# A change to a kernel

A Trainium2 kernel in raw Bass. Each change is traced through the code before it is run; then its result is given, and at the end why.

## The inputs

From the reference program:

~~~python
D_MODEL = 1024
BATCH = 1
SEQ = 256
DEPTH = 2
ATT_HEADS = 4
ATT_HEAD_DIM = 64
ATT_WIDTH = ATT_HEADS * ATT_HEAD_DIM
DILATED_PATTERNS = ((128, 1), (512, 4), (2048, 16))
POOL_WINDOWS = (2, 4, 8, 16)
POOL_GROUP_DIM = 64
POOL_WIDTH = len(POOL_WINDOWS) * POOL_GROUP_DIM
DN_HEADS = 4
DN_HEAD_DIM = 128
DN_WIDTH = DN_HEADS * DN_HEAD_DIM
DN_CONV = 4
DN_CHUNK = 64
MIX_WIDTH = ATT_WIDTH + POOL_WIDTH + DN_WIDTH
IN_SPLITS = (ATT_WIDTH, ATT_WIDTH, ATT_WIDTH, POOL_WIDTH,
             DN_WIDTH, DN_WIDTH, DN_WIDTH, DN_WIDTH, DN_HEADS, DN_HEADS)
IN_WIDTH = sum(IN_SPLITS)
D_FF = 2816
ROPE_THETA = 10000.0
EPS = 1e-6
kernel_name = "hybrid_dilated_pool_deltanet_macaron"
_drawn_inputs = setup_inputs
def setup_inputs(seed: int = 0) -> dict:
    key = jax.random.key(seed)
    ks = jax.random.split(key, 24)
    nrm = lambda kk, shape, fan_in: jax.random.normal(kk, shape, jnp.float32) * (fan_in ** -0.5)
    gain = lambda kk, shape: 1.0 + 0.05 * jax.random.normal(kk, shape, jnp.float32)
    L = DEPTH
    x = jax.random.normal(ks[0], (BATCH, SEQ, D_MODEL), jnp.float32)
    positions = jnp.broadcast_to(jnp.arange(SEQ, dtype=jnp.int32), (BATCH, SEQ))
    dt = jnp.exp(jax.random.uniform(ks[12], (L, DN_HEADS), jnp.float32,
                                    math.log(1e-3), math.log(1e-1)))
    dt_bias = dt + jnp.log(-jnp.expm1(-dt))
    a_log = jnp.log(jax.random.uniform(ks[11], (L, DN_HEADS), jnp.float32, 1.0, 16.0))
    return {
        "x": x,
        "positions": positions,
        "ffn1_norm": gain(ks[1], (L, D_MODEL)),
        "ffn1_w_gate": nrm(ks[2], (L, D_MODEL, D_FF), D_MODEL),
        "ffn1_w_up": nrm(ks[3], (L, D_MODEL, D_FF), D_MODEL),
        "ffn1_w_down": nrm(ks[4], (L, D_FF, D_MODEL), D_FF),
        "mix_norm": gain(ks[5], (L, D_MODEL)),
        "w_in": nrm(ks[6], (L, D_MODEL, IN_WIDTH), D_MODEL),
        "pool_w": nrm(ks[7], (L, len(POOL_WINDOWS), POOL_GROUP_DIM, POOL_GROUP_DIM), POOL_GROUP_DIM),
        "pool_scale": gain(ks[8], (L, POOL_WIDTH)),
        "dn_conv_w": nrm(ks[9], (L, DN_CONV, 3 * DN_WIDTH), DN_CONV),
        "dn_a_log": a_log,
        "dn_dt_bias": dt_bias,
        "dn_out_norm": gain(ks[13], (L, DN_HEAD_DIM)),
        "w_out": nrm(ks[14], (L, MIX_WIDTH, D_MODEL), MIX_WIDTH),
        "ffn2_norm": gain(ks[15], (L, D_MODEL)),
        "ffn2_w_gate": nrm(ks[16], (L, D_MODEL, D_FF), D_MODEL),
        "ffn2_w_up": nrm(ks[17], (L, D_MODEL, D_FF), D_MODEL),
        "ffn2_w_down": nrm(ks[18], (L, D_FF, D_MODEL), D_FF),
        "final_norm": gain(ks[19], (D_MODEL,)),
    }
def setup_inputs(seed=0):
    import zlib
    import numpy as np
    out = dict(_drawn_inputs(seed))
    spreads = {}
    factors = {}
    for name, (base, spread) in spreads.items():
        noise = np.random.default_rng([zlib.crc32(name.encode()), seed]).standard_normal(out[name].shape)
        drawn = base * np.exp(spread * noise) if base else spread * noise
        out[name] = jnp.asarray(drawn.astype(out[name].dtype))
    for name, factor in factors.items():
        out[name] = (out[name] * factor).astype(out[name].dtype)
    return out
~~~

## The kernel

This version passes the check below. Parts that the changes do not touch are left out, as marked.

~~~python
import math
from contextlib import ExitStack
import numpy as np
import concourse.bass as bass
from concourse import mybir
F32 = mybir.dt.float32
F32R = mybir.dt.float32r
I32 = mybir.dt.int32
ALU = mybir.AluOpType
ACT = mybir.ActivationFunctionType
AX = mybir.AxisListType
P = 128
D_MODEL = 1024
SEQ = 256
# ... lines 15 to 17 left out
HALVES = SEQ // P
KT = D_MODEL // P
# ... lines 20 to 25 left out
    layer, n = layer + n // 3, n % 3
# ... lines 27 to 34 left out
DN_HEADS = 4
DN_SCALE = 128 ** -0.5
TAPS = 4
UNITS = HALVES * DN_HEADS
# ... lines 39 to 41 left out
SLOTS = 6
OUT_PIECES = KT
OUT_ORDER = (2, 3, 0, 1, 4, 5, 6, 7)
POS_GATES, POS_QK, POS_V, POS_Z, POS_LATE, FIRST_OUT = 6, 7, 15, 19, 23, 25
ATT_EARLY = 6
ATT_BANKS = (0, 1, 2, 0, 1, 2, 2, 3)
MIX_SLOTS = [0, 1, 3, 4, 2, 5] * 3 + [0, 1, 3, 4, 2, 0, 1] + [5, 3, 4, 2, 0, 1, 5, 2]
MIX_PIECES = len(MIX_SLOTS)
assert MIX_PIECES == FIRST_OUT + OUT_PIECES
FFN_PIECES = 3 * TILES
LAYER_PIECES = 2 * FFN_PIECES + MIX_PIECES
MIX_BASE = FFN_PIECES
# ... lines 54 to 60 left out
def mix_occupant(i):
    for q in range(i - 1, -1, -1):
        if MIX_SLOTS[q] == MIX_SLOTS[i]:
            return q
# ... lines 65 to 75 stand in the diff
C_FIRST = C_ONES + P
# ... lines 77 to 83 stand in the diff
C_END = C_GATE + 2 * DN_HEADS
R_CONV = 0
# ... lines 86 to 88 left out
def constants():
    c = np.zeros((P, C_END), np.float32)
    r, k = np.arange(P)[:, None], np.arange(P)[None, :]
# ... lines 92 to 99 stand in the diff
        c[:, C_LEVEL + n * EVEN:C_LEVEL + (n + 1) * EVEN] = full.reshape(P, -1, 2, s)[:, :, 0, :].reshape(P, EVEN)
    c[:, C_GATE:C_GATE + GATES] = r % GATES == np.arange(GATES)[None, :]
    c[:, C_ONES:C_ONES + P] = 1.0
    for n, away in enumerate((0, P, 0)):
        d = away + r - k
        count = np.zeros_like(d)
# ... lines 106 to 111 left out
        at = C_POOL + g * (SEQ + P)
# ... lines 113 to 119 left out
    def __init__(self, sem, per_layer, start=0):
        self.sem, self.per_layer, self.start = sem, per_layer, start
    def at(self, layer, n):
        return self.sem, layer * self.per_layer + n + self.start
def build(nc, x, positions, ffn1_norm, ffn1_w_gate, ffn1_w_up, ffn1_w_down, mix_norm, w_in, pool_w,
# ... lines 125 to 127 left out
    with ctx:
        def sb(name, shape, dt=F32):
            return ctx.enter_context(nc.sbuf_tensor(name, shape, dt))
        def signal(name, per_layer=0, start=0):
            return Signal(ctx.enter_context(nc.semaphore(name)), per_layer, start)
        cst = sb("cst", [P, C_END])
        xr = sb("xr", [P, HALVES, D_MODEL])
        X = sb("X", [P, KT, 2, SEQ], F32R)
        Xh, Xl = X[:, :, 0, :], X[:, :, 1, :]
        raw = sb("raw", [P, SLOTS, D_MODEL])
        Wh = sb("Wh", [P, SLOTS, D_MODEL], F32R)
        Wl = sb("Wl", [P, SLOTS, D_MODEL], F32R)
# ... lines 140 to 171 left out
        dec = sb("dec", [P, UNITS, P])
        grow = sb("grow", [P, UNITS, P])
        arena_at = nc.sbuf_base
        arena = sb("arena", [P, 4 * UNITS * P])
        four = nc.alloc_sbuf_tensor_at("four", [P, 4, UNITS, P], F32, offset=arena_at)
        X0 = nc.alloc_sbuf_tensor_at("X0", [P, KT, 2, SEQ], F32R, offset=arena_at)
# ... lines 178 to 185 stand in the diff
        kT = sb("kT", [P, 2, SEQ])
        pr = sb("pr", [P, 2, 3 * P])
# ... lines 188 to 207 left out
        bank = [ctx.enter_context(nc.psum_tensor(f"bank{i}", [P, NW], F32)) for i in range(8)]
# ... lines 209 to 237 left out
        hi_cast = signal("hi_cast", LAYER_PIECES)
# ... lines 239 to 256 left out
        xs_hi = signal("xs_hi", 4)
        xs_lo = signal("xs_lo", 4)
# ... lines 259 to 277 left out
        proj = signal("proj", 16)
# ... lines 279 to 288 left out
        gates_proj = signal("gates_proj", 1)
# ... lines 290 to 300 left out
        diff_done = signal("diff_done", 2)
# ... lines 302 to 304 left out
        lt_seen = signal("lt_seen", 2)
        at_done = signal("at_done", 4)
# ... lines 307 to 314 stand in the diff
        pm_done = signal("pm_done", 2 * N_LEVELS)
        dd_done = signal("dd_done", 2 * N_LEVELS)
        dt_done = signal("dt_done", 2 * len(LEVELS))
        dt_edge = signal("dt_edge", 4)
# ... lines 319 to 345 left out
        att_in = signal("att_in", 8)
# ... lines 347 to 369 left out
        def cols(ap, layer, first, width=P):
            return ap[layer, :, bass.ds(first, width)].rearrange("(k p) c -> p k c", p=P)
        def piece(t, s):
            return t[:, s, :].rearrange("p (k c) -> p k c", k=KT)
        block = ctx.enter_context(nc.Block())
        @block.sync
        def _(sp):
            for c in range(HALVES):
                sp.dma_start(xr[:, c, :], x[0, c * P:(c + 1) * P, :]).then_inc(x_in[c].sem, 16)
            def load(layer, index, s, src, dst):
                sp.wait_ge(*lo_cast.at(layer, index - SLOTS + 1))
                sp.dma_start(dst, src).then_inc(landed[s].sem, 16)
# ... lines 382 to 388 left out
            def load_ffn(layer, f):
                if f == 1:
                    gate, up, down = FFN[f]
                    for s in (3, 4, 0, 1, 5, 2):
                        t, j = divmod(s, 3)
                        last = max(i for i in range(MIX_PIECES) if MIX_SLOTS[i] == s)
                        sp.wait_ge(*lo_cast.at(layer, MIX_BASE + last + 1))
                        src = (cols(gate, layer, t * P), cols(up, layer, t * P), down[layer, t * P:(t + 1) * P, :])[j]
                        sp.dma_start(raw[:, s, :] if j == 2 else piece(raw, s), src).then_inc(landed[s].sem, 16)
# ... lines 398 to 405 left out
            for layer in range(DEPTH):
                load_ffn(layer, 0)
                for i in range(MIX_PIECES):
                    s, q = MIX_SLOTS[i], mix_occupant(i)
                    sp.wait_ge(*lo_cast.at(layer, MIX_BASE + q + 1 if q >= 0
                                           else FFN_BASE[0] + FFN_PIECES - SLOTS + s + 1))
                    if i < FIRST_OUT:
# ... lines 413 to 417 left out
                        src = cols(w_in, layer, first, width)
                        dst = raw[:, s, 0:KT * width].rearrange("p (k c) -> p k c", k=KT)
                    else:
                        k = OUT_ORDER[i - FIRST_OUT]
                        src, dst = w_out[layer, k * P:(k + 1) * P, :], raw[:, s, :]
                    sp.dma_start(dst, src).then_inc(landed[s].sem, 16)
# ... lines 424 to 433 left out
        def _(pool):
# ... lines 435 to 497 left out
            pool.dma_start(cst[:, C_FIRST:], consts[:, C_FIRST:]).then_inc(masks_in.sem, 16)
            for layer in range(DEPTH):
                ffn(layer, 0)
                for p in range(KT // 2):
                    b = slice(2 * p, 2 * p + 2)
                    pool.wait_ge(*xs_hi.at(layer, p + 1))
                    nc.gpsimd.tensor_tensor(Xl[:, b, :], xs[:, b, :], Xh[:, b, :].bitcast(F32),
                                            ALU.subtract).then_inc(xs_lo.sem, 1)
# ... lines 506 to 513 stand in the diff
                                        ALU.mult).then_inc(tri_g.sem, 1)
                for c in range(HALVES):
                    pool.wait_ge(*lt_raw.at(layer, 2 * c + 2))
                    pool.sem_inc(lt_seen.sem, 1)
                    u = LT[:, 4 * c:4 * c + 4, :]
                    nc.gpsimd.affine_select(out=u, in_=u, compare_op=ALU.not_equal, fill=one, base=0,
# ... lines 520 to 540 left out
        def _(pe):
            for s, n in ((gates_done, 2), (ups_done, 2), (downs_done, 2)):
                pe.sem_inc(s.sem, n)
            def turn_norms():
                pe.wait_ge(norms_in.sem, 16 * 3)
                norms = 3 * DEPTH * KT
                nc.tensor.transpose(bank[7][:, 0:norms], nrm_rows, cst[0:norms, C_IDENT:C_IDENT + norms]).then_inc(
                    norms_turned.sem, 1)
            def turn_params():
                pe.wait_ge(rows_in.sem, 16 * 3)
                for l in range(DEPTH):
                    nc.tensor.transpose(bank[2][:, l * P:l * P + R_END], prm_rows[:, l, :],
                                        cst[0:R_END, C_IDENT:C_IDENT + R_END]).then_inc(prm_turned.sem, 1)
            def three(outp, lh, ll, rh, rl, start, stop):
                nc.tensor.matmul(outp, lh, rh, start=start, stop=False)
                nc.tensor.matmul(outp, lh, rl, start=False, stop=False)
                return nc.tensor.matmul(outp, ll, rh, start=False, stop=stop)
            def column_piece(outp, s, ready=None):
                for k in range(KT):
                    if ready is not None and k % 2 == 0:
                        ready(k // 2)
                    m = three(outp, piece(Wh, s)[:, k, :], piece(Wl, s)[:, k, :], Xh[:, k, :], Xl[:, k, :],
                              k == 0, k == KT - 1)
                return m
            def wide_piece(b, s, layer, index):
                pe.wait_ge(*hi_cast.at(layer, index + 1))
# ... lines 567 to 590 left out
            def first_pair(layer, f, between):
                n, T, base = 2 * f, f * TILES, FFN_BASE[f]
                def half(b, s, i, wait=False):
                    if i == 0:
                        pe.wait_ge(*hi_cast.at(layer, base + s + 1))
# ... lines 596 to 631 left out
            def att_part(layer, j, ks, ready=None):
# ... lines 633 to 635 left out
                s0, s1, t = MIX_SLOTS[pos], MIX_SLOTS[pos + 1], slice(c * P, (c + 1) * P)
                xh, xl = (X0h, X0l) if early else (Xh, Xl)
                pair = slice(s0, s1 + 1, s1 - s0)
# ... lines 639 to 646 left out
            def enter_mixer(layer):
                def ready(i):
                    block_ready(layer, 1, i)
                def split(pos):
                    pe.wait_ge(*lo_cast.at(layer, MIX_BASE + pos + 1))
# ... lines 652 to 738 left out
            def mixer(layer):
                def split(i):
                    pe.wait_ge(*lo_cast.at(layer, MIX_BASE + i + 1))
                pe.wait_ge(masks_in.sem, 16)
                enter_mixer(layer)
                for i in range(8):
                    split(POS_QK + i)
                    if i == 0:
                        pe.wait_ge(*att_read.at(layer, ATT_EARLY))
                    if i == 1:
                        pe.wait_ge(*gates_copied.at(layer, 1))
                    column_piece(bank[i][:, 0:SEQ], MIX_SLOTS[POS_QK + i],
                                 (lambda p: pe.wait_ge(*xs_lo.at(layer, p + 1))) if i == 0 else None).then_inc(proj.sem, 1)
                for h in range(2):
                    split(POS_V + h)
                    pe.wait_ge(*convd.at(layer, 2 + h))
                    column_piece(bank[1 + h][:, 0:SEQ], MIX_SLOTS[POS_V + h]).then_inc(proj.sem, 1)
# ... lines 756 to 770 left out
                for h in (2, 3):
# ... lines 772 to 778 left out
                    column_piece(bank[(5 + h) % 8][:, 0:SEQ], MIX_SLOTS[POS_V + h]).then_inc(proj.sem, 1)
                def z_piece(h):
                    split(POS_Z + h)
                    pe.wait_ge(*ln2.at(layer, 2 + h))
                    column_piece(bank[4 + h][:, 0:SEQ], MIX_SLOTS[POS_Z + h]).then_inc(proj.sem, 1)
# ... lines 784 to 795 left out
                for n in range(4):
# ... lines 797 to 806 left out
                    for j in range(2):
                        c, h = divmod(2 * n + j, DN_HEADS)
                        t = slice(c * P, (c + 1) * P)
# ... lines 810 to 819 stand in the diff
                    for h in range(DN_HEADS):
                        m = nc.tensor.transpose(bank[6 + c][:, h * P:(h + 1) * P], VT[:, h, c * P:(c + 1) * P], ident)
# ... lines 822 to 826 left out
                def turn_qk():
                    pe.wait_ge(*roped.at(layer, 4))
                    for j in range(2):
                        for c in range(HALVES):
                            for pair in range(2):
# ... lines 832 to 856 stand in the diff
                    if n == 0:
                        pe.wait_ge(*d0_done.at(layer, c + 1))
                        pe.wait_ge(*z_act.at(layer, c + 1))
# ... lines 860 to 867 stand in the diff
                def level_d(n, c):
                    pe.wait_ge(*pm_done.at(layer, 2 * n + c + 1))
                    if n == 0:
                        pe.wait_ge(*v_copied.at(layer, c + 1))
# ... lines 872 to 879 stand in the diff
                    pe.wait_ge(*d_done.at(layer, 6 + c + 1))
# ... lines 881 to 935 stand in the diff
                    b = bank[h % 2]
                    if h >= 2:
# ... lines 938 to 977 left out
                def out_quarter(pos, c, n):
                    s, k = MIX_SLOTS[FIRST_OUT + pos], OUT_ORDER[pos]
                    return three(acc[c][n][:, :], Xh[:, k, c * P:(c + 1) * P], Xl[:, k, c * P:(c + 1) * P],
                                 Wh[:, s, n * NW:(n + 1) * NW], Wl[:, s, n * NW:(n + 1) * NW],
                                 pos == 0, pos == KT - 1)
                def out_product(pos):
                    out_ready_for(pos)
                    for c in range(HALVES):
                        for n in range(2):
# ... lines 987 to 992 stand in the diff
                m.then_inc(vn_ps.sem, 1)
                scores(0)
                scores(1)
                pe.wait_ge(*att_read.at(layer, 8))
                for j in range(2):
                    for a in range(2):
                        g = 2 * j + a
                        at = C_POOL + g * (SEQ + P)
                        u = slice(768 + g * POOL_DIM, 768 + (g + 1) * POOL_DIM)
                        ob = bank[2 + j][a * POOL_DIM:(a + 1) * POOL_DIM, :]
                        nc.tensor.matmul(ob[:, 0:SEQ], big[:, 0, u], cst[:, at:at + SEQ], start=True, stop=False,
                                         skip_group_check=True)
                        m = nc.tensor.matmul(ob[:, P:SEQ], big[:, 1, u], cst[:, at + SEQ:at + SEQ + P],
# ... lines 1006 to 1011 stand in the diff
                m.then_inc(st_ps.sem, 1)
# ... lines 1013 to 1089 left out
        def _(act):
            def hi(s):
                return nc.scalar.activation(Wh[:, s, :], raw[:, s, :], ACT.Copy).then_inc(hi_cast.sem, 1)
            def hi_mix(layer, i):
                s = MIX_SLOTS[i]
                act.wait_ge(landed[s].sem, layer * landed[s].per_layer
                            + 16 * (SLOT_USES_FFN + MIX_SLOTS[:i].count(s) + 1))
                sig, n = mix_free(i)
                act.wait_ge(*sig.at(layer, n))
                if i == POS_GATES:
                    nc.scalar.activation(gate_weights[:, :, 0, :], gate_raw, ACT.Copy).then_inc(hi_cast.sem, 1)
                else:
                    hi(s)
# ... lines 1103 to 1120 left out
            def norm_final():
# ... lines 1122 to 1133 left out
                nc.scalar.activation(big[:, 1, 0:NW], big[:, 1, 0:NW], ACT.Copy, scale=stat[:, 1, 7:8]).then_inc(out_act.sem, 1)
                act.wait_ge(out_act.sem, 1)
                act.dma_start(out[0, P:SEQ, 0:NW], big[:, 1, 0:NW]).then_inc(out_written.sem, 16)
            def enter(layer, n):
# ... lines 1138 to 1142 left out
                def split(j):
                    k = SPLIT_ORDER[j]
                    if j % 4 >= 2:
                        act.wait_ge(*xl_done.at(layer, 8 * n + j - 1))
                    nc.scalar.activation((X0h if n == 1 else Xh)[:, k, :], xt(n, k), ACT.Copy,
                                         scale=nrm_all[:, n, layer, k:k + 1]).then_inc(xh_done.sem, 1)
# ... lines 1149 to 1177 left out
            def gate_low(layer, f, t, par):
# ... lines 1179 to 1181 left out
                nc.scalar.activation(low[:, 0, par, :], gbank[par][:, SEQ:], ACT.Copy).then_inc(glow_done.sem, 1)
# ... lines 1183 to 1186 left out
            def up_low(layer, f, t, par):
# ... lines 1188 to 1190 left out
                nc.scalar.activation(low[:, 1, par, :], ubank[par][:, SEQ:], ACT.Copy).then_inc(ulow_done.sem, 1)
            def hidden_high(layer, f, t, par):
# ... lines 1193 to 1195 left out
                nc.scalar.activation(aH[:, par, :], hid[:, par, :], ACT.Copy).then_inc(ah_done.sem, 1)
# ... lines 1197 to 1217 left out
            def last_step(layer, f, follow):
# ... lines 1219 to 1226 left out
                nc.scalar.activation(aH[:, 1, 0:P], hid[:, 1, 0:P], ACT.Copy).then_inc(half_ah.sem, 1)
                act.wait_ge(*mul_done.at(layer, (f + 1) * TILES))
                nc.scalar.activation(aH[:, 1, P:], hid[:, 1, P:], ACT.Copy).then_inc(ah_done.sem, 1)
# ... lines 1230 to 1239 left out
            def mixer(layer):
# ... lines 1241 to 1243 left out
                def conv_first(i):
                    col = R_CONV + 3 * 3 * DN_HEADS + tap_row(i)
                    act.wait_ge(*proj.at(layer, i + 1))
# ... lines 1247 to 1264 left out
                def z_silu(h):
                    act.wait_ge(*proj.at(layer, 13 + h))
                    nc.scalar.activation(SZ[:, h, :], bank[(4, 5, 2, 3)[h]][:, 0:SEQ],
                                         ACT.Silu).then_inc(z_act.sem, 1)
                def copy_half(j):
                    g, c = divmod(j, 2)
                    at = slice(2 * g * P, (2 * g + 2) * P)
                    act.wait_ge(*att_in.at(layer, j + 1))
                    src = bank[ATT_BANKS[j]][:, 0:2 * P]
                    if j < ATT_EARLY:
                        act.wait_ge(*rcol_done.at(layer, c + 1))
                        act.wait_ge(*ss_done.at(layer, 8))
                        op = nc.scalar.activation(big[:, c, at], src, ACT.Copy, scale=stat[:, c, 7:8])
                    else:
                        op = nc.scalar.activation(big[:, c, at], src, ACT.Copy)
                    op.then_inc(att_read.sem, 1)
                def scaled_high(p):
                    b = slice(2 * p, 2 * p + 2)
                    act.wait_ge(*xs_raw.at(layer, 2 * p + 2))
                    nc.scalar.activation(Xh[:, b, :], xs[:, b, :], ACT.Copy).then_inc(xs_hi.sem, 1)
# ... lines 1285 to 1288 left out
                copy_half(2)
                hi_mix(layer, 6)
                scaled_high(0)
                scaled_high(1)
                hi_mix(layer, 7)
# ... lines 1294 to 1302 stand in the diff
                act.wait_ge(*prm_set.at(layer, 1))
                for i in range(8):
                    hi_mix(layer, i + 12)
# ... lines 1306 to 1335 left out
                for c in range(HALVES):
                    act.wait_ge(*diff_done.at(layer, c + 1))
# ... lines 1338 to 1340 left out
                z_silu(0)
                z_silu(1)
                for i in range(8, 12):
                    conv_silu(i)
# ... lines 1345 to 1351 stand in the diff
                    nc.scalar.activation(V[:, 4 * c:4 * c + 4, :].rearrange("p u d -> p (u d)"), bank[6 + c][:, :],
                                         ACT.Copy).then_inc(v_copied.sem, 1)
                act.wait_ge(*k_turned.at(layer, 1))
                nc.scalar.activation(Kn.rearrange("p u d -> p (u d)"), bank[0][:, :], ACT.Copy).then_inc(k_copied.sem, 1)
                for n, s in enumerate(LEVELS):
# ... lines 1357 to 1383 stand in the diff
                    nc.scalar.activation(DT[0:HALF, 4 * c:4 * c + 4, HALF:],
                                         bank[6 + c][0:HALF, 0:4 * HALF].rearrange("p (u s) -> p u s", u=4),
                                         ACT.Copy).then_inc(dt_edge.sem, 1)
                copy_half(7)
                for j in range(2):
                    act.wait_ge(*qk_turned.at(layer, j + 1))
                    nc.scalar.activation((qT, kT)[j][:, :, :].rearrange("p a t -> p (a t)"), bank[j][:, :],
                                         ACT.Copy).then_inc(qk_copied.sem, 1)
# ... lines 1392 to 1411 left out
                def copy_weights(h):
                    act.wait_ge(*pr_turned.at(layer, h + 1))
                    nc.scalar.activation(prT[:, h % 2, :], bank[7][:, 0:3 * P], ACT.Copy).then_inc(pr_copied.sem, 1)
                act.wait_ge(*st_ps.at(layer, 1))
                nc.scalar.activation(St.rearrange("p u d -> p (u d)"), bank[7][:, :], ACT.Copy).then_inc(st_done.sem, 1)
# ... lines 1417 to 1419 left out
                nc.scalar.activation(O[:, 0:4, :].rearrange("p u d -> p (u d)"), bank[4][:, :],
                                     ACT.Copy).then_inc(o_done.sem, 1)
                for j in range(2):
                    act.wait_ge(*pool_ps.at(layer, j + 1))
                    nc.scalar.activation(pooled[:, j, :], bank[2 + j][:, 0:SEQ], ACT.Copy).then_inc(pool_copied.sem, 1)
# ... lines 1425 to 1437 left out
                nc.scalar.activation(Xh[:, 0, :], bank[4][:, 0:SEQ], ACT.Copy).then_inc(att_hi.sem, 1)
# ... lines 1439 to 1441 left out
                nc.scalar.activation(Xh[:, 1, :], bank[5][:, 0:SEQ], ACT.Copy).then_inc(att_hi.sem, 1)
                for c in range(HALVES):
                    act.wait_ge(*y_gated.at(layer, c + 1))
                    nc.scalar.activation(Xh[:, 4:8, c * P:(c + 1) * P], Yf[:, 4 * c:4 * c + 4, :],
                                         ACT.Copy).then_inc(y_hi.sem, 1)
                hi_mix(layer, 31)
                hi_mix(layer, 32)
            act.dma_start(cst[:, 0:C_FIRST], consts[:, 0:C_FIRST]).then_inc(consts_in.sem, 16)
# ... lines 1450 to 1479 left out
        def _(dve):
# ... lines 1481 to 1483 left out
            def lo_piece(layer, index, s):
                dve.wait_ge(*hi_cast.at(layer, index + 1))
                lo(s)
            def lo_mix(layer, i):
                lo_piece(layer, MIX_BASE + i, MIX_SLOTS[i])
            def lo_gates(layer):
                dve.wait_ge(*hi_cast.at(layer, MIX_BASE + POS_GATES + 1))
# ... lines 1491 to 1504 left out
            def enter(layer, n, update_quarter=None):
                def split(j):
                    k = SPLIT_ORDER[j]
                    dve.wait_ge(*xh_done.at(layer, 8 * n + j + 1))
                    h, l = (X0h, X0l) if n == 1 else (Xh, Xl)
                    nc.vector.scalar_tensor_tensor(l[:, k, :], xt(n, k), nrm_all[:, n, layer, k:k + 1],
                                                   h[:, k, :].bitcast(F32), ALU.mult, ALU.subtract).then_inc(xl_done.sem, 1)
# ... lines 1512 to 1593 left out
            def step(layer, f, t, par):
                s = 3 * (1 - par)
                def cast(j):
                    dve.wait_ge(*hi_cast.at(layer, t * 3 + (FFN_BASE[f] + 3 + j + 1)))
# ... lines 1598 to 1659 left out
            def mixer(layer):
                def conv_rest(i):
                    src = ([bank[b] for b in range(8)] + [bank[1], bank[2], bank[7], bank[0]])[i]
# ... lines 1663 to 1688 left out
                lo_mix(layer, 4)
                lo_mix(layer, 5)
                take_root(layer, 1)
                dve.wait_ge(*rb_done.at(layer, 2))
# ... lines 1693 to 1704 stand in the diff
                lo_mix(layer, 20)
                conv_rest(8)
                lo_mix(layer, 21)
# ... lines 1708 to 1744 left out
                for c in range(HALVES):
# ... lines 1746 to 1750 left out
                    op.then_inc(diff_done.sem, 1)
                dve.wait_ge(*eg_done.at(layer, 1))
                nc.vector.tensor_scalar(neg_e[:, 0:8], eg[:, 0:8], -1.0, None, ALU.mult).then_inc(neg_eg.sem, 1)
                def unit_gram(n):
# ... lines 1755 to 1758 left out
                    for j in range(2):
                        u = 2 * n + j
                        op = nc.vector.scalar_tensor_tensor(LT[:, u, :], b[:, j, 1, :], beta[:, u:u + 1], dec[:, u, :],
                                                            ALU.mult, ALU.mult)
                    op.then_inc(lt_raw.sem, 1)
                    nc.vector.tensor_tensor(aT[:, 2 * n:2 * n + 2, :], b[:, :, 0, :], dec[:, 2 * n:2 * n + 2, :],
                                            ALU.mult).then_inc(at_done.sem, 1)
# ... lines 1766 to 1783 stand in the diff
                        if n:
                            turn_blocks(n, c)
                        dve.wait_ge(*p_done.at(layer, 2 * n + c + 1))
                        nc.vector.tensor_tensor(PM[:, 4 * c:4 * c + 4, 0:EVEN],
                                                bank[4 + c][:, 0:4 * EVEN].rearrange("p (u t) -> p u t", u=4), mask,
                                                ALU.mult).then_inc(pm_done.sem, 1)
                    lo_mix(layer, POS_LATE + n)
# ... lines 1791 to 1809 stand in the diff
                    u = slice(4 * c, 4 * c + 4)
                    dve.wait_ge(*vn_ps.at(layer, c + 1))
                    nc.vector.tensor_tensor(Vn[:, u, :], bank[(4, 7)[c]][:, :].rearrange("p (u d) -> p u d", u=4),
                                            beta[:, u].unsqueeze(2).broadcast_to([P, 4, P]), ALU.mult).then_inc(vn_done.sem, 1)
# ... lines 1814 to 1864 left out
                nc.vector.tensor_tensor(QS, bank[6][:, :].rearrange("p (u d) -> p u d", u=4),
                                        eg[:, 4:8].unsqueeze(2).broadcast_to([P, 4, P]), ALU.mult).then_inc(qs_done.sem, 1)
# ... lines 1867 to 1874 left out
                for j in range(2):
                    dve.wait_ge(*pool_hi.at(layer, j + 1))
                    nc.vector.scalar_tensor_tensor(Xl[:, 2 + j, :], bank[2 + j][:, 0:SEQ],
                                                   prm[:, R_PSCALE + j:R_PSCALE + j + 1],
                                                   Xh[:, 2 + j, :].bitcast(F32), ALU.mult, ALU.subtract).then_inc(pool_lo.sem, 1)
# ... lines 1880 to 1899 left out
                for c in range(HALVES):
                    dve.wait_ge(*y_hi.at(layer, c + 1))
                    nc.vector.tensor_tensor(Xl[:, 4:8, c * P:(c + 1) * P], Yf[:, 4 * c:4 * c + 4, :],
                                            Xh[:, 4:8, c * P:(c + 1) * P].bitcast(F32), ALU.subtract).then_inc(y_lo.sem, 1)
# ... lines 1904 to 1968 left out
~~~

## The check

Each version is built for the chip and then run in the instruction-level simulator with its race detector on. The run must end, and the outputs must be finite and agree with the reference within bounds. A version can fail by a data race, a semaphore race, a deadlock, NaN or inf, wrong values, a read of memory that it has not written, or a refusal by the build. The simulator fills memory that was never written with NaN and refuses most reads of bytes that still belong to an earlier tile. The race detector takes semaphore waits and drains, with what follows from them, as order. Queue order serves between TensorE's matmuls and transposes, except in the row-tile case below; on another engine it does not order a compute instruction's write after an earlier compute instruction's read, whatever the distance. It also counts as data races, when nothing orders them, two engines on one PSUM bank and 32-partition quadrant, reads included; two matmuls from different row tiles of one tiling mode into one bank and quadrant; and two Pool instructions in which different Q7 cores both read or both write the same 16 partitions, the cores being counted from each operand's start partition. A wait on an engine's compute instruction covers its earlier compute instructions. Most reads of SBUF or PSUM bytes last written under another tensor's name are refused, padding included.

## Change 1, to the kernel above

~~~diff
--- before.py
+++ after.py
@@ -65,11 +65,13 @@
     return -1
 LN_EXP, SILU = "natural_log_exp_and_others", "silu_and_others"
 LEVELS = (2, 4, 8, 16)
+Z_LEVELS = 2
 N_LEVELS = len(LEVELS) + 2
-BLOCK = 32
-QUARTERS = [slice(BLOCK * i, BLOCK * (i + 1)) for i in range(P // BLOCK)]
-EVEN = BLOCK // 2
 HALF = P // 2
+BLOCKS = [slice(0, HALF), slice(HALF, P)]
+QUARTER = P // 4
+QUARTERS = [slice(QUARTER * i, QUARTER * (i + 1)) for i in range(4)]
+EVEN = HALF // 2
 C_IDENT = 0
 C_FREQ = C_IDENT + P
 C_ONES = C_FREQ + ATT_DIM // 2
@@ -77,7 +79,7 @@
 C_TRI = C_FIRST
 C_NEG = C_TRI + P
 C_PAIR = C_NEG + P
-C_LEVEL = C_PAIR + BLOCK
+C_LEVEL = C_PAIR + HALF
 C_ATT = C_LEVEL + EVEN * len(LEVELS)
 C_POOL = C_ATT + 3 * P
 C_GATE = C_POOL + len(POOL_WINDOWS) * (SEQ + P)
@@ -92,8 +94,8 @@
     c[:, C_IDENT:C_IDENT + P] = r == k
     c[:, C_TRI:C_TRI + P] = r <= k
     c[:, C_NEG:C_NEG + P] = np.where(r <= k, 0.0, -1e30)
-    q, e = r % BLOCK, np.arange(BLOCK)[None, :]
-    c[:, C_PAIR:C_PAIR + BLOCK] = np.where(q == e, 1.0, np.where((q % 2 == 0) & (e == q + 1), -1.0, 0.0))
+    q, e = r % HALF, np.arange(HALF)[None, :]
+    c[:, C_PAIR:C_PAIR + HALF] = np.where(q == e, 1.0, np.where((q % 2 == 0) & (e == q + 1), -1.0, 0.0))
     for n, s in enumerate(LEVELS):
         below = ((q // s) % 2 == 1) & (e // s == q // s - 1)
         full = np.where(q == e, 1.0, np.where(below, -1.0, 0.0))
@@ -178,8 +180,8 @@
         LT, aT, Dm, DT = (four[:, i, :, :] for i in range(4))
         X0h, X0l = X0[:, :, 0, :], X0[:, :, 1, :]
         PM = sb("PM", [P, UNITS, P])
-        D32 = sb("D32", [P, UNITS, BLOCK])
-        T32 = sb("T32", [P, UNITS, BLOCK])
+        D64 = sb("D64", [P, UNITS, HALF])
+        T64 = sb("T64", [P, UNITS, HALF])
         qkr = sb("qkr", [P, HALVES, 512])
         rtmp = VT[:, :, :].rearrange("p (c a) t -> p c (a t)", c=HALVES)
         qT = sb("qT", [P, 2, SEQ])
@@ -307,8 +309,7 @@
         lt_done = signal("lt_done", 2)
         dt0_done = signal("dt0_done", 1)
         cleared = signal("cleared", 1)
-        dm_joined = signal("dm_joined", 1)
-        dt_joined = signal("dt_joined", 1)
+        dt_joined = signal("dt_joined", 2)
         d0_done = signal("d0_done", 2)
         d_done = signal("d_done", 2 * N_LEVELS - 2)
         p_done = signal("p_done", 2 * N_LEVELS)
@@ -506,8 +507,7 @@
                 if layer == 0:
                     trig_tables()
                 pool.wait_ge(*gates_proj.at(layer, 1))
-                nc.gpsimd.memset(Dm[0:BLOCK, :, BLOCK:HALF], 0.0)
-                nc.gpsimd.memset(DT[:, :, :], 0.0).then_inc(cleared.sem, 1)
+                nc.gpsimd.memset(DT[:, :, 0:HALF], 0.0).then_inc(cleared.sem, 1)
                 pool.wait_ge(*gstep.at(layer, 16))
                 nc.gpsimd.tensor_tensor(grow[:, :, :], tri.unsqueeze(1).broadcast_to([P, UNITS, P]),
                                         ga[:, 9, 0:8].unsqueeze(2).broadcast_to([P, UNITS, P]),
@@ -810,10 +810,9 @@
                         m = nc.tensor.matmul(b[:, j * SEQ:(j + 1) * SEQ].rearrange("p (a t) -> p a t", a=2),
                                              QK[:, h, 1, t], QK[:, h, :, t], start=True, stop=True)
                     m.then_inc(gram.sem, 1)
-                for h in (2, 3):
-                    split(POS_Z + h)
-                    pe.wait_ge(*diff_done.at(layer, h - 1))
-                    column_piece(bank[h][:, 0:SEQ], MIX_SLOTS[POS_Z + h]).then_inc(proj.sem, 1)
+                split(POS_Z + 2)
+                pe.wait_ge(*diff_done.at(layer, 1))
+                column_piece(bank[2][:, 0:SEQ], MIX_SLOTS[POS_Z + 2]).then_inc(proj.sem, 1)
                 for c in range(HALVES):
                     pe.wait_ge(*conv_act.at(layer, 12))
                     pe.wait_ge(*at_done.at(layer, c + 1))
@@ -832,25 +831,26 @@
                                 m = nc.tensor.transpose(bank[j][:, pair * SEQ + c * P:pair * SEQ + (c + 1) * P],
                                                         qkr[:, c, j * 256 + pair * P:j * 256 + (pair + 1) * P], ident)
                         m.then_inc(qk_turned.sem, 1)
-                def late_of(j):
-                    c = j % 2
-                    s0, s1 = MIX_SLOTS[POS_LATE], MIX_SLOTS[POS_LATE + 1]
-                    return (bank[ATT_BANKS[j]][:, 0:2 * P].rearrange("p (s c) -> p s c", s=2),
-                            slice(c * P, (c + 1) * P), slice(s0, s1 + 1, s1 - s0))
-                def late_high(j, ks):
-                    out, t, pair = late_of(j)
-                    pe.wait_ge(*hi_cast.at(layer, MIX_BASE + POS_LATE + 2))
+                def z_part(ks):
+                    s = MIX_SLOTS[POS_Z + 3]
+                    split(POS_Z + 3)
+                    pe.wait_ge(*diff_done.at(layer, 2))
+                    for k in ks:
+                        m = three(bank[3][:, 0:SEQ], piece(Wh, s)[:, k, :], piece(Wl, s)[:, k, :], Xh[:, k, :], Xl[:, k, :],
+                                  k == 0, k == KT - 1)
+                    if ks[-1] == KT - 1:
+                        m.then_inc(proj.sem, 1)
+                def att_late(j, ks):
+                    s0, s1, t = MIX_SLOTS[POS_LATE], MIX_SLOTS[POS_LATE + 1], slice((j % 2) * P, (j % 2 + 1) * P)
+                    pair = slice(s0, s1 + 1, s1 - s0)
+                    out = bank[ATT_BANKS[j]][:, 0:2 * P].rearrange("p (s c) -> p s c", s=2)
+                    split(POS_LATE + 1)
                     pe.wait_ge(*z_act.at(layer, j - ATT_EARLY + 3))
                     for k in ks:
-                        w = Wh[:, pair, k * P:(k + 1) * P]
-                        nc.tensor.matmul(out, Xh[:, k, t], w, start=k == 0, stop=False)
-                        nc.tensor.matmul(out, Xl[:, k, t], w, start=False, stop=False)
-                def late_low(j, ks):
-                    out, t, pair = late_of(j)
-                    split(POS_LATE + 1)
-                    for k in ks:
-                        m = nc.tensor.matmul(out, Xh[:, k, t], Wl[:, pair, k * P:(k + 1) * P], start=False, stop=k == KT - 1)
-                    return m
+                        w = slice(k * P, (k + 1) * P)
+                        m = three(out, Xh[:, k, t], Xl[:, k, t], Wh[:, pair, w], Wl[:, pair, w], k == 0, k == KT - 1)
+                    if ks[-1] == KT - 1:
+                        m.then_inc(att_in.sem, 1)
                 def units(c):
                     return [(h, 4 * c + h) for h in range(DN_HEADS)]
                 def level_p(n, c):
@@ -860,8 +860,8 @@
                     else:
                         pe.wait_ge(*d_done.at(layer, 2 * (n - 1) + c + 1))
                     for h, u in units(c):
-                        for q in QUARTERS:
-                            even = D32[q, u, :].rearrange("p (n a s) -> p n a s", a=2, s=LEVELS[n])[:, :, 0, :]
+                        for q in BLOCKS:
+                            even = D64[q, u, :].rearrange("p (n a s) -> p n a s", a=2, s=LEVELS[n])[:, :, 0, :]
                             m = nc.tensor.matmul(bank[4 + c][q, h * EVEN:(h + 1) * EVEN], LT[q, u, q], even,
                                                  start=True, stop=True)
                     m.then_inc(p_done.sem, 1)
@@ -872,8 +872,8 @@
                     else:
                         pe.wait_ge(*dt_done.at(layer, 2 * (n - 1) + c + 1))
                     for h, u in units(c):
-                        for q in QUARTERS:
-                            m = nc.tensor.matmul(bank[6 + c][q, h * EVEN:(h + 1) * EVEN], T32[q, u, :], PM[q, u, 0:EVEN],
+                        for q in BLOCKS:
+                            m = nc.tensor.matmul(bank[6 + c][q, h * EVEN:(h + 1) * EVEN], T64[q, u, :], PM[q, u, 0:EVEN],
                                                  start=True, stop=True)
                     m.then_inc(dd_done.sem, 1)
                 def quarter_p(c):
@@ -881,55 +881,54 @@
                     for h, u in units(c):
                         for i in range(2):
                             even, odd = QUARTERS[2 * i], QUARTERS[2 * i + 1]
-                            m = nc.tensor.matmul(bank[4 + c][odd, h * BLOCK:(h + 1) * BLOCK], LT[even, u, odd], D32[even, u, :],
-                                                 start=True, stop=True)
+                            m = nc.tensor.matmul(bank[4 + c][odd, h * QUARTER:(h + 1) * QUARTER], LT[even, u, odd],
+                                                 D64[even, u, 0:QUARTER], start=True, stop=True)
                     m.then_inc(p_done.sem, 1)
                 def quarter_d(c):
                     pe.wait_ge(*pm_done.at(layer, 8 + c + 1))
                     pe.wait_ge(*dt_done.at(layer, 6 + c + 1))
                     q = QUARTERS
                     for h, u in units(c):
-                        at = slice(h * BLOCK, (h + 1) * BLOCK)
-                        nc.tensor.matmul(bank[6 + c][q[1], at], T32[q[1], u, :], PM[q[1], u, 0:BLOCK], start=True, stop=True)
-                        nc.tensor.matmul(bank[6 + c][q[0], at], PM[q[1], u, 0:BLOCK], T32[q[1], u, :], start=True, stop=True)
-                        m = nc.tensor.matmul(bank[6 + c][q[2], at], PM[q[3], u, 0:BLOCK], T32[q[3], u, :],
+                        at = slice(h * QUARTER, (h + 1) * QUARTER)
+                        nc.tensor.matmul(bank[6 + c][q[1], at], T64[q[1], u, QUARTER:], PM[q[1], u, 0:QUARTER], start=True, stop=True)
+                        nc.tensor.matmul(bank[6 + c][q[0], at], PM[q[1], u, 0:QUARTER], T64[q[1], u, QUARTER:], start=True, stop=True)
+                        m = nc.tensor.matmul(bank[6 + c][q[2], at], PM[q[3], u, 0:QUARTER], T64[q[3], u, QUARTER:],
                                              start=True, stop=True)
                     m.then_inc(dd_done.sem, 1)
                 def half_p(c):
                     pe.wait_ge(*d_done.at(layer, 8 + c + 1))
-                    pe.wait_ge(*dm_joined.at(layer, 1))
                     for h, u in units(c):
                         m = nc.tensor.matmul(bank[4 + c][HALF:, h * HALF:(h + 1) * HALF], LT[0:HALF, u, HALF:],
-                                             Dm[0:HALF, u, 0:HALF], start=True, stop=True)
+                                             D64[0:HALF, u, :], start=True, stop=True)
                     m.then_inc(p_done.sem, 1)
                 def half_d(c):
                     pe.wait_ge(*pm_done.at(layer, 10 + c + 1))
                     pe.wait_ge(*dt_edge.at(layer, c + 1))
-                    pe.wait_ge(*dt_joined.at(layer, 1))
                     for h, u in units(c):
                         m = nc.tensor.matmul(bank[6 + c][0:HALF, h * HALF:(h + 1) * HALF], PM[HALF:, u, 0:HALF],
-                                             DT[HALF:, u, HALF:], start=True, stop=True)
+                                             T64[HALF:, u, :], start=True, stop=True)
                     m.then_inc(dd_done.sem, 1)
                 for n in range(len(LEVELS)):
-                    j, k = ATT_EARLY + n // 2, 4 * (n % 2)
+                    fill = z_part if n < Z_LEVELS else (lambda ks: att_late(6, ks))
+                    k = 4 * (n % 2)
                     for c in range(HALVES):
                         level_p(n, c)
-                    late_high(j, range(k, k + 2))
+                    fill(range(k, k + 2))
                     for c in range(HALVES):
                         level_d(n, c)
-                    late_high(j, range(k + 2, k + 4))
+                    fill(range(k + 2, k + 4))
                 for c in range(HALVES):
                     quarter_p(c)
-                late_low(6, range(0, 4))
+                att_late(7, range(0, 2))
                 for c in range(HALVES):
                     quarter_d(c)
-                late_low(6, range(4, 8)).then_inc(att_in.sem, 1)
+                att_late(7, range(2, 4))
                 for c in range(HALVES):
                     half_p(c)
-                late_low(7, range(0, 4))
+                att_late(7, range(4, 6))
                 for c in range(HALVES):
                     half_d(c)
-                late_low(7, range(4, 8)).then_inc(att_in.sem, 1)
+                att_late(7, range(6, 8))
                 turn_qk()
                 def scores(h):
                     j, r = h // 2, (h % 2) * ATT_DIM
@@ -987,6 +986,7 @@
                             m = out_quarter(pos, c, n)
                     m.then_inc(out_used.sem, 1)
                 pe.wait_ge(*dt_edge.at(layer, 3))
+                pe.wait_ge(*dt_joined.at(layer, 1))
                 pe.wait_ge(*pm_done.at(layer, 2 * N_LEVELS))
                 for h in range(DN_HEADS):
                     m = nc.tensor.matmul(bank[4][:, h * P:(h + 1) * P], DT[:, h, :], V[:, h, :], start=True, stop=True)
@@ -1006,6 +1006,7 @@
                                              start=False, stop=True, skip_group_check=True)
                     m.then_inc(pool_ps.sem, 1)
                 pe.wait_ge(*dt_edge.at(layer, 4))
+                pe.wait_ge(*dt_joined.at(layer, 2))
                 pe.wait_ge(*vd_done.at(layer, 1))
                 for h in range(DN_HEADS):
                     m = nc.tensor.matmul(bank[7][:, h * P:(h + 1) * P], Kn[:, h, :], Vd[:, h, :], start=True, stop=True)
@@ -1294,9 +1295,9 @@
                 scaled_high(2)
                 scaled_high(3)
                 copy_half(3)
+                copy_half(4)
                 hi_mix(layer, 8)
                 hi_mix(layer, 9)
-                copy_half(4)
                 copy_half(5)
                 hi_mix(layer, 10)
                 hi_mix(layer, 11)
@@ -1345,7 +1346,6 @@
                 for i in (25, 26, 27):
                     hi_mix(layer, i)
                 z_silu(2)
-                z_silu(3)
                 for c in range(HALVES):
                     act.wait_ge(*v_turned.at(layer, c + 1))
                     act.wait_ge(*normed.at(layer, 4))
@@ -1357,27 +1357,23 @@
                     for c in range(HALVES):
                         act.wait_ge(*dd_done.at(layer, 2 * n + c + 1))
                         src = bank[6 + c][:, 0:4 * EVEN].rearrange("p (u n s) -> p u n s", u=4, s=s)
-                        even = D32[:, 4 * c:4 * c + 4, :].rearrange("p u (n a s) -> p u n a s", a=2, s=s)[:, :, :, 0, :]
+                        even = D64[:, 4 * c:4 * c + 4, :].rearrange("p u (n a s) -> p u n a s", a=2, s=s)[:, :, :, 0, :]
                         nc.scalar.activation(even, src, ACT.Copy).then_inc(d_done.sem, 1)
-                    if n == 0:
-                        hi_mix(layer, 28)
-                    if n == 1:
+                    if n == Z_LEVELS - 1:
+                        z_silu(3)
+                    if n == Z_LEVELS:
                         act.preload_act_table_set(LN_EXP)
-                act.wait_ge(*cleared.at(layer, 1))
-                act.wait_ge(*d_done.at(layer, 8))
-                nc.scalar.activation(Dm[QUARTERS[0], :, QUARTERS[0]], D32[QUARTERS[0], :, :], ACT.Copy)
-                nc.scalar.activation(Dm[QUARTERS[1], :, QUARTERS[1]], D32[QUARTERS[1], :, :],
-                                     ACT.Copy).then_inc(dm_joined.sem, 1)
+                hi_mix(layer, 28)
                 def edge(c):
                     return slice(4 * c, 4 * c + 4), bank[6 + c][:, 0:P].rearrange("p (u s) -> p u s", u=4)
                 for c in range(HALVES):
                     u, src = edge(c)
                     act.wait_ge(*dd_done.at(layer, 8 + c + 1))
-                    nc.scalar.activation(Dm[32:64, u, 0:32], src[32:64, :, :], ACT.Copy).then_inc(d_done.sem, 1)
+                    nc.scalar.activation(D64[32:64, u, 0:32], src[32:64, :, :], ACT.Copy).then_inc(d_done.sem, 1)
                 for c in range(HALVES):
                     u, src = edge(c)
-                    nc.scalar.activation(DT[0:32, u, 32:64], src[0:32, :, :], ACT.Copy)
-                    nc.scalar.activation(DT[64:96, u, 96:128], src[64:96, :, :], ACT.Copy).then_inc(dt_edge.sem, 1)
+                    nc.scalar.activation(T64[0:32, u, 32:64], src[0:32, :, :], ACT.Copy)
+                    nc.scalar.activation(T64[64:96, u, 32:64], src[64:96, :, :], ACT.Copy).then_inc(dt_edge.sem, 1)
                 copy_half(6)
                 for c in range(HALVES):
                     act.wait_ge(*dd_done.at(layer, 10 + c + 1))
@@ -1693,12 +1689,14 @@
                 for k in range(KT):
                     scaled(k)
                 lo_gates(layer)
-                for i in range(7, 12):
+                for i in range(7, 10):
                     lo_mix(layer, i)
                 dve.wait_ge(*gates_proj.at(layer, 1))
                 rows = rB[0:2 * GATES, :].unsqueeze(1).broadcast_to([2 * GATES, 2, SEQ])
                 nc.vector.tensor_tensor(gate_cols, bank[1][0:2 * GATES, :].rearrange("p (i t) -> p i t", i=2), rows,
                                         ALU.mult).then_inc(gates_copied.sem, 1)
+                for i in range(10, 12):
+                    lo_mix(layer, i)
                 for i in range(8):
                     lo_mix(layer, i + 12)
                     conv_rest(i)
@@ -1766,18 +1764,18 @@
                 for n in range(4):
                     unit_gram(n)
                 dve.wait_ge(*lt_done.at(layer, 2))
-                for q in QUARTERS:
-                    pair = cst[q, C_PAIR:C_PAIR + BLOCK].unsqueeze(1).broadcast_to([BLOCK, UNITS, BLOCK])
-                    op = nc.vector.tensor_tensor(T32[q, :, :], LT[q, :, q], pair, ALU.mult)
+                for q in BLOCKS:
+                    pair = cst[q, C_PAIR:C_PAIR + HALF].unsqueeze(1).broadcast_to([HALF, UNITS, HALF])
+                    op = nc.vector.tensor_tensor(T64[q, :, :], LT[q, :, q], pair, ALU.mult)
                 op.then_inc(dt0_done.sem, 1)
                 def flat(x, c):
                     return x[:, 4 * c:4 * c + 4, :].rearrange("p u d -> p (u d)")
                 dve.wait_ge(*dt0_done.at(layer, 1))
                 for c in range(HALVES):
-                    nc.vector.transpose(flat(D32, c), flat(T32, c)).then_inc(d0_done.sem, 1)
+                    nc.vector.transpose(flat(D64, c), flat(T64, c)).then_inc(d0_done.sem, 1)
                 def turn_blocks(n, c):
                     dve.wait_ge(*d_done.at(layer, 2 * (n - 1) + c + 1))
-                    nc.vector.transpose(flat(T32, c), flat(D32, c)).then_inc(dt_done.sem, 1)
+                    nc.vector.transpose(flat(T64, c), flat(D64, c)).then_inc(dt_done.sem, 1)
                 for n in range(len(LEVELS)):
                     mask = cst[:, C_LEVEL + n * EVEN:C_LEVEL + (n + 1) * EVEN].unsqueeze(1).broadcast_to([P, 4, EVEN])
                     for c in range(HALVES):
@@ -1791,19 +1789,21 @@
                 for c in range(HALVES):
                     turn_blocks(len(LEVELS), c)
                     dve.wait_ge(*p_done.at(layer, 8 + c + 1))
-                    nc.vector.tensor_scalar(PM[:, 4 * c:4 * c + 4, 0:BLOCK],
-                                            bank[4 + c][:, 0:4 * BLOCK].rearrange("p (u t) -> p u t", u=4), -1.0, None,
+                    nc.vector.tensor_scalar(PM[:, 4 * c:4 * c + 4, 0:QUARTER],
+                                            bank[4 + c][:, 0:4 * QUARTER].rearrange("p (u t) -> p u t", u=4), -1.0, None,
                                             ALU.mult).then_inc(pm_done.sem, 1)
-                dve.wait_ge(*cleared.at(layer, 1))
-                dve.wait_ge(*dt_done.at(layer, 8))
-                for q in QUARTERS:
-                    op = nc.vector.tensor_copy(DT[q, :, q], T32[q, :, :])
-                op.then_inc(dt_joined.sem, 1)
                 for c in range(HALVES):
                     dve.wait_ge(*p_done.at(layer, 10 + c + 1))
                     nc.vector.tensor_scalar(PM[HALF:, 4 * c:4 * c + 4, 0:HALF],
                                             bank[4 + c][HALF:, 0:4 * HALF].rearrange("p (u t) -> p u t", u=4), -1.0, None,
                                             ALU.mult).then_inc(pm_done.sem, 1)
+                dve.wait_ge(*cleared.at(layer, 1))
+                for c in range(HALVES):
+                    u = slice(4 * c, 4 * c + 4)
+                    dve.wait_ge(*dt_edge.at(layer, c + 1))
+                    for q in BLOCKS:
+                        op = nc.vector.tensor_copy(DT[q, u, q], T64[q, u, :])
+                    op.then_inc(dt_joined.sem, 1)
                 lo_mix(layer, 27)
                 lo_mix(layer, 28)
                 def new_values(c):
~~~

### Trace

1. Hunks in order.
- Constants: `Z_LEVELS = 2`; `BLOCK` (32) gives way to `BLOCKS` (0:64, 64:128) and `QUARTER` = 32; `EVEN` goes from 16 to 32.
- `C_LEVEL`, `constants()`: the pair mask is 64 wide, `q = r % 64`.
- `D32`, `T32` [128, 8, 32] become `D64`, `T64` [128, 8, 64].
- Signals: `dm_joined` removed; `dt_joined` 2 per layer.
- Pool: `Dm` memset removed; `DT` memset narrowed to columns 0:64.
- PE: only z piece 2 stays before the V transposes; `z_part` (bank 3) and `att_late` replace `late_high`/`late_low`.
- PE `level_p`, `level_d`: matmuls over `BLOCKS` into banks 4+c and 6+c.
- PE `quarter_*`, `half_*`: operands from `D64`/`T64`; waits on `dm_joined`, `dt_joined` dropped; new fill order.
- PE: `dt_joined` waits 1 and 2 before the `DT` products.
- ACT: `copy_half(4)` earlier; `z_silu(3)` and `hi_mix(layer, 28)` later; `Dm` join removed; edges go to `D64`/`T64`.
- DVE: `gate_cols` earlier; `T64` built per block; transposes; `DT` join moved after `dt_edge`.

2. Shapes and space. The level mask is `full.reshape(P, -1, 2, s)[:, :, 0, :]`, 32 of 64 columns for s = 2 to 16, equal to `EVEN`. `C_LEVEL = C_PAIR + HALF` matches the pair width. Growth per partition: 2 × 1024 B for the tiles and (32 + 64) × 4 = 384 B for `cst`. The level copy reads `bank[6 + c][:, 0:128]` as u=4, n=32/s and writes the even columns of `D64`, also 32 per unit. The shapes agree.

3. First writes. `nc.vector.tensor_tensor(T64[q, :, :], LT[q, :, q], pair, ALU.mult)` for both blocks fills `T64`; both inputs start at partition 0 or both at 64, so they share a quadrant. `dt0_done` orders the transposes, which fill `D64` four units at a time. `DT`: the memset gives columns 0:64, the join gives `DT[0:64, u, 0:64]` and `DT[64:128, u, 64:128]`, ACT gives `DT[0:HALF, u, HALF:]`. All four parts are written.

4. Does the wider transpose keep the values? The Trainium skill, "VectorE: DVE Perf Modes", states that the DVE transpose turns 32×32 blocks independently. The diagonal blocks (partitions 0:32 × columns 0:32, partitions 32:64 × columns 32:64) turn correctly. The off-diagonal blocks stay in place; the pair mask is zero there, and for s ≤ 16 the level mask `e // s == q // s - 1` with odd `q // s` never crosses a 32 boundary, so they remain zero. `quarter_p` reads `D64[even, u, 0:QUARTER]`, the diagonal block for partitions 0:32 and 64:96; `quarter_d` reads `T64[q[1], u, QUARTER:]`, the diagonal block of odd quarters. `D64[32:64, u, 0:32]` then completes what `half_p` reads, replacing `Dm`. On the printed lines the algebra carries over.

5. `level_p(0, 0)` by hand, destination bank 4, `EVEN` = 32.
- h=0, q=0:64: out `bank[4][0:64, 0:32]`, lhsT `LT[0:64, 0, 0:64]`: row tile 0, quadrants 0, 1.
- h=0, q=64:128: out `bank[4][64:128, 0:32]`, lhsT `LT[64:128, 0, 64:128]`: row tile 64, quadrants 2, 3.
- h=3: columns 96:128, same two tiles.
Different row tiles write different quadrants; each quadrant of banks 4 and 5 sees one row tile. `level_d` has the same pattern on banks 6 and 7. No conflict arises inside the levels.

6. Tiling modes over time. Before the change the levels ran 32×32 tiles and `half_p`, `half_d` were the only 64×64 matmuls on banks 4+c and 6+c respectively. Now the levels are 64×64 too. Do two row tiles of that mode meet in one bank and quadrant without order?
- `half_p(c)`: row tile 0 (`LT[0:HALF, u, HALF:]`) into `bank[4 + c][HALF:]`; `level_p(3, c)` wrote those quadrants from row tile 64. `half_p` waits `d_done` 9+c, from ACT's edge copy after `dd_done` 9+c, after `pm_done` 9+c, after `p_done` 9+c on `quarter_p(c)`, a later PE instruction than `level_p(3, c)`. A wait covers earlier instructions, so this is ordered.
- `half_d(c)`: row tile 64 into `bank[6 + c][0:HALF]`; `level_d(3, c)` wrote it from row tile 0. It waits `pm_done` 11+c, after `p_done` 11+c on `half_p(c)`. Ordered as well.

7. `quarter_d(c)`, 32×32 mode. `bank[6 + c][q[1]]` and `[q[0]]` come from row tile 32, `[q[2]]` from row tile 96: one row tile per quadrant. Before the change `level_d` in the same mode was the earlier writer; now it is another mode, and `pm_done` 9+c orders it anyway. `quarter_p` writes q1 from row 0 and q3 from row 64. Its wait `d_done` 7+c does not itself pass through a PSUM reader of bank 4+c directly, but `dd_done` 7+c follows `pm_done` 7+c, which closes it. DVE then reads all partitions of `bank[4 + c][:, 0:128]`; q0 and q2 hold level data over columns 0:128, so they are written.

8. New writes into tiles that others read.
- ACT writes `D64[32:64, u, 0:32]` after `dd_done` 9+c. Readers: `turn_blocks(4, c)` (`dt_done` 7+c, waited by `quarter_d(c)`) and earlier PE matmuls, covered by the same wait.
- ACT writes `T64[0:32, u, 32:64]` and `T64[64:96, u, 32:64]` with no wait of its own, but ACT has already passed `dd_done` 9 and 10. That covers `quarter_d`'s reads and, through `dt_done` 7 and 8, DVE's writes of `T64`.
- `half_d` reads `T64[HALF:, u, :]` after `dt_edge` c+1; the DVE join waits the same count and `cleared`.
- ACT's `DT[0:HALF, u, HALF:]` lost its own `cleared` wait. The memset no longer touches those columns. `DT` aliases `X0` in the arena; the memset waited `gates_proj`, and ACT's waits on `dd_done` cover all earlier PE reads.

9. Fills and counts. `z_part` for n=0,1 runs k 0–1, 2–3, 4–5, 6–7 and increments `proj` once at k=7: total stays 16, and `z_silu(3)` waits 13+3 = 16. ACT reaches it after the n=1 copies (`dd_done` 3, 4); PE's last `z_part` follows `level_d(1, 1)` and waits only `lo_cast` for piece 22 and `diff_done` 2, both earlier on DVE. `att_late(6, …)` on bank 2 waits `z_act` 3 and `split(24)`; DVE runs `lo_mix` 23+n after level n, so piece 24 is done at n=1. `att_late(7, …)` on bank 3 waits `z_act` 4. `att_in` reaches 7 and 8 in order. `z_act` c+1 in `level_p` is unchanged.

10. `hi_mix(layer, 28)` moved later. Cast order stays 25, 26, 27, 28. Piece 28 uses slot 2, last held by piece 22, z piece 3; its `mix_free` should now be met, since `proj` 16 has fired. The body of `mix_free` is left out. DVE's `lo_mix(layer, 28)` comes after the join, and ACT passes the cast before the edges, so no cycle forms. The table preload now follows `z_silu(3)`.

11. Early reorders. `copy_half(4)` needs `att_in` 5, whose early parts use pieces below 6, not casts 8 or 9. `gate_cols` now precedes `lo_mix` 10 and 11; `gates_proj` comes from `enter_mixer`, whose lines are left out, while pieces 10 and 11 are first split in the QK loop after it. `lo_cast` order is kept.

12. Weighing. No printed line gives a race, an unwritten read, a count mismatch or a cycle. The riskiest new access is `half_d` writing `bank[6 + c][0:HALF]` from row tile 64 in the mode the levels now share, closed by `pe.wait_ge(*pm_done.at(layer, 10 + c + 1))`. The forecast is a pass, with residual risk in the omitted lines.

Verdict before the run: it passes the check (chance of passing: 77 in 100).

### Result

The version passed the check.

## Why change 1 passed

A near version failed with a data race:

~~~text
RaceCondition: Serialization hazard (Pool instruction with Q7 core 4 writing SBUF partitions 64-79 then Pool instruction with Q7 core 0 writing SBUF partitions 64-79): the earlier instruction is Pool instruction #212 and engine Pool is only synchronized with Pool instructions through #208 when the current instruction issues; two Q7 cores both reading, or both writing, the same 16 SBUF partitions at the same time can corrupt data and hang the Pool engine (seen on trn2 hardware). Make the Pool engine wait for the earlier instruction's completion before it issues the current one.
Earlier instruction:
[cut]
~~~

From that version to this one:

~~~diff
--- before.py
+++ after.py
@@ -508,6 +508,5 @@
                     trig_tables()
                 pool.wait_ge(*gates_proj.at(layer, 1))
-                nc.gpsimd.memset(DT[HALF:, :, 0:HALF], 0.0).then_inc(cleared.sem, 1)
-                pool.wait_ge(*cleared.at(layer, 1))
+                nc.gpsimd.memset(DT[:, :, 0:HALF], 0.0).then_inc(cleared.sem, 1)
                 pool.wait_ge(*gstep.at(layer, 16))
                 nc.gpsimd.tensor_tensor(grow[:, :, :], tri.unsqueeze(1).broadcast_to([P, UNITS, P]),
~~~

The weak point is the narrowed Pool memset. The join fills `DT[0:64, u, 0:64]` and `DT[64:128, u, 64:128]`, and ACT fills `DT[0:HALF, u, HALF:]`, so only partitions 64:128, columns 0:64 need zeros. The near version cleared just that with `memset(DT[HALF:, :, 0:HALF], 0.0)`.

The deciding rule comes from the check and the message: two unordered Pool instructions race when different Q7 cores, counted from each operand's start partition, write the same 16 partitions. Starting at 64, core 0 writes 64-79. The earlier instruction, #212, wrote them from core 4 (64/16), so it started at partition 0; likely an `Xl` subtract or a write in `trig_tables()`, as the message is cut. Pool was synchronized only through #208. The near version's `pool.wait_ge(*cleared.at(layer, 1))` follows the memset, so it cannot order the memset after #212.

`memset(DT[:, :, 0:HALF], 0.0)` starts at partition 0, so core 4 writes 64-79, as in the `Xl` subtracts and the `grow` product; no wait is needed. Both memsets of the earlier passing kernel also began at partition 0. The surplus zeros are overwritten by the join, which waits `cleared`.

The message says that the fault was seen on trn2 hardware; no chip run is shown here.

The trace in hindsight. Steps 3, 6 and 8 carried the forecast: full first writes of `T64`, `D64` and `DT`, and the `pm_done` chains between row tiles. The gap is the Pool queue: steps 3 and 8 checked the memset's columns but never its start partition or its Pool neighbours, where the near version failed; step 12 named `half_d` as riskiest instead. Left-out lines underlay step 6 ("the only 64×64 matmuls on banks 4+c and 6+c"; the pool products of `pwl` and `pooled`, which are cut, are 64×64 too, but on banks 2 and 3), step 9 (the `lo_mix` of piece 22), step 10 (`mix_free`) and step 11 (`att_part`, `enter_mixer`). The pass settles, for the simulator, the deadlock and race doubts of steps 9 to 11.

To carry over. When a Pool instruction's partition range is narrowed or shifted, count its Q7 cores from the operand's start partition and compare with the unordered Pool instructions both before and after it; a wait placed after it does not order it against earlier ones.
